# A change to a kernel

A Trainium2 kernel in Tile. Each change is traced through the code before it is run; then its result is given, and at the end why.

## The inputs

From the reference program:

~~~python
D_MODEL = 1024
BATCH = 1
SEQ = 1024
DEPTH = 1
SB_HEADS = 8
SB_HEAD_DIM = 128
SB_WIDTH = SB_HEADS * SB_HEAD_DIM
SB_BLOCK = 128
GDN_HEADS = 8
GDN_HEAD_DIM = 128
GDN_WIDTH = GDN_HEADS * GDN_HEAD_DIM
GDN_CONV = 4
GDN_CHUNK = 64
PEER_HEADS = 8
PEER_N_KEYS = 128
PEER_N_EXPERTS = PEER_N_KEYS * PEER_N_KEYS
PEER_D_KEY = 256
PEER_HALF = PEER_D_KEY // 2
PEER_TOPK = 16
PEER_TOKEN_BLOCK = 128
IN_WIDTH = 3 * SB_WIDTH + 3 * GDN_WIDTH + GDN_WIDTH + 2 * GDN_HEADS + 2 * D_MODEL
EPS = 1e-6
kernel_name = "hybrid_stickbreak_gdn_peer_block"
_drawn_inputs = setup_inputs
def setup_inputs(seed: int = 0) -> dict:
    key = jax.random.key(seed)
    ks = jax.random.split(key, 20)
    f32 = jnp.float32
    nrm = lambda k, shape, scale: jax.random.normal(k, shape, f32) * scale
    gain = lambda k, shape: 1.0 + 0.02 * jax.random.normal(k, shape, f32)
    dt = jnp.exp(jax.random.uniform(ks[7], (DEPTH, GDN_HEADS), f32, np.log(1e-3), np.log(1e-1)))
    return {
        "x": jax.random.normal(ks[0], (BATCH, SEQ, D_MODEL), f32),
        "mix_norm_w": gain(ks[1], (DEPTH, D_MODEL)),
        "w_in": nrm(ks[2], (DEPTH, D_MODEL, IN_WIDTH), D_MODEL ** -0.5),
        "sb_q_norm_w": gain(ks[3], (DEPTH, SB_HEAD_DIM)),
        "sb_k_norm_w": gain(ks[4], (DEPTH, SB_HEAD_DIM)),
        "gdn_conv_w": nrm(ks[5], (DEPTH, GDN_CONV, 3 * GDN_WIDTH), GDN_CONV ** -0.5),
        "gdn_a_log": jnp.log(jax.random.uniform(ks[6], (DEPTH, GDN_HEADS), f32, 1.0, 16.0)),
        "gdn_dt_bias": dt + jnp.log(-jnp.expm1(-dt)),
        "gdn_out_norm_w": gain(ks[8], (DEPTH, GDN_HEAD_DIM)),
        "w_branch_sb": nrm(ks[9], (DEPTH, SB_WIDTH, D_MODEL), SB_WIDTH ** -0.5),
        "w_branch_gdn": nrm(ks[10], (DEPTH, GDN_WIDTH, D_MODEL), GDN_WIDTH ** -0.5),
        "w_out": nrm(ks[11], (DEPTH, D_MODEL, D_MODEL), D_MODEL ** -0.5),
        "ffn_norm_w": gain(ks[12], (DEPTH, D_MODEL)),
        "peer_w_q": nrm(ks[13], (DEPTH, D_MODEL, PEER_HEADS * PEER_D_KEY), D_MODEL ** -0.5),
        "peer_keys1": nrm(ks[14], (DEPTH, PEER_HEADS, PEER_N_KEYS, PEER_HALF), PEER_HALF ** -0.5),
        "peer_keys2": nrm(ks[15], (DEPTH, PEER_HEADS, PEER_N_KEYS, PEER_HALF), PEER_HALF ** -0.5),
        "peer_u": nrm(ks[16], (DEPTH, PEER_N_EXPERTS, D_MODEL), D_MODEL ** -0.5),
        "peer_v": nrm(ks[17], (DEPTH, PEER_N_EXPERTS, D_MODEL), PEER_TOPK ** -0.5),
    }
def setup_inputs(seed=0):
    import zlib
    import numpy as np
    out = dict(_drawn_inputs(seed))
    spreads = {}
    factors = {'mix_norm_w': 2.896,
     'sb_q_norm_w': 7.777,
     'sb_k_norm_w': 7.49,
     'gdn_out_norm_w': 4.96,
     'ffn_norm_w': 24.874}
    for name, (base, spread) in spreads.items():
        noise = np.random.default_rng([zlib.crc32(name.encode()), seed]).standard_normal(out[name].shape)
        drawn = base * np.exp(spread * noise) if base else spread * noise
        out[name] = __import__('jax').numpy.asarray(drawn.astype(out[name].dtype))
    for name, factor in factors.items():
        out[name] = (out[name] * factor).astype(out[name].dtype)
    return out
~~~

## The kernel

This version passes the check below. Parts that the changes do not touch are left out, as marked.

~~~python
from contextlib import ExitStack, contextmanager
import numpy as np
import concourse.bass as bass
import concourse.tile as tile
from concourse import mybir
F32 = mybir.dt.float32
F32R = mybir.dt.float32r
BF16 = mybir.dt.bfloat16
I32 = mybir.dt.int32
U32 = mybir.dt.uint32
AF = mybir.ActivationFunctionType
OP = mybir.AluOpType
AX = mybir.AxisListType
PSUM = bass.MemoryType.PSUM
DRAM = bass.MemoryType.DRAM
P = 128
D = 1024
S = 1024
H = 8
TH = 512
NTB = TH // P
GT = 32
KD = D // P
CB = 256
EPS = 1e-6
PACE = dict(sb=1.1, gdn=1.8, logits=2.5, merge=4.0, out=1.5, route=1.0, table=0, dense=5.0)
NEG = -1e30
C_Q, C_K, C_V = 0, 1024, 2048
C_GQ, C_GK, C_GV, C_GZ = 3072, 4096, 5120, 6144
C_BA = 7168
C_GS, C_GG = 7184, 8208
class Block:
    def __init__(self, tc, ins, out):
        self.tc, self.nc, self.i, self.out, self.tok, self.turn = tc, tc.nc, ins, out, 0, 0
        self.rows, self.due = None, 0.0
    @contextmanager
    def later(self, n):
        self.tc.cur_priority += n
        yield
        self.tc.cur_priority -= n
    def acts(self, ins):
        self.tc.stamp_issue_order_token(ins.ins, f"acttab{self.tok}")
    def back_to_exp(self):
        self.acts(self.nc.scalar.preload_act_table_set("natural_log_exp_and_others"))
        self.tok += 1
    def split(self, hi, lo, src, scale=None):
        nc = self.nc
        if scale is None:
            nc.scalar.copy(hi, src)
            nc.vector.tensor_tensor(lo, src, hi.bitcast(F32), op=OP.subtract)
        else:
            nc.scalar.activation(hi, src, AF.Copy, scale=scale)
            nc.vector.scalar_tensor_tensor(lo, src, scale, hi.bitcast(F32), op0=OP.mult, op1=OP.subtract)
    def mm3(self, out, l, r, first, last):
        mm = self.nc.tensor.matmul
        mm(out, l[0], r[0], start=first, stop=False)
        mm(out, l[0], r[1], start=False, stop=False)
        mm(out, l[1], r[0], start=False, stop=last)
    def rsqrt(self, out, x, pool, n):
        nc = self.nc
        a = pool.tile([P, n], F32, name="rs_a")
        nc.scalar.activation(a, x, AF.Ln)
        nc.scalar.activation(a, a, AF.Exp, scale=-0.5)
        b = pool.tile([P, n], F32, name="rs_b")
        nc.vector.tensor_tensor(b, a, a, op=OP.mult)
        nc.vector.tensor_tensor(b, b, x, op=OP.mult)
        nc.vector.tensor_scalar(b, b, -0.5, 1.5, op0=OP.mult, op1=OP.add)
        nc.vector.tensor_tensor(out, a, b, op=OP.mult)
    def load_w(self, src, c0, n=CB):
        hi = self.wp.tile([P, KD, n], F32R, name="w_hi")
        lo = self.wp.tile([P, KD, n], F32R, name="w_lo")
        for k0 in range(0, KD, 4):
            raw = self.wraw.tile([P, 4, n], F32, name="w_raw")
            self.nc.sync.dma_start(raw, src[k0 * P:(k0 + 4) * P, c0:c0 + n].rearrange("(k p) n -> p k n", p=P))
            for k in range(k0, k0 + 4, 2):
                self.split(hi[:, k:k + 2], lo[:, k:k + 2], raw[:, k - k0:k - k0 + 2])
        return hi, lo
    def pzt(self, shape):
        self.turn ^= 1
        return self.pz.tile(shape, F32, name=f"pz{self.turn}")
    def proj_T(self, out, w, x, j):
        for k in range(KD):
            self.mm3(out, [a[:, k, j * P:(j + 1) * P] for a in w], [a[:, k] for a in x], k == 0, k == KD - 1)
    def proj_N(self, out, w, x, tb):
        for k in range(KD):
            self.mm3(out, [a[:, k, tb * P:(tb + 1) * P] for a in x], [a[:, k] for a in w], k == 0, k == KD - 1)
    def consts(self, cp, cg, cm, tp):
        nc, i = self.nc, self.i
        jp = tp.tile([P, P], I32, name="jp")
        nc.gpsimd.iota(jp, pattern=[[1, P]], base=0, channel_multiplier=-1)
        self.ident = cp.tile([P, P], F32, name="ident")
        nc.vector.tensor_scalar(self.ident, jp, 0.0, None, op0=OP.is_equal)
        self.identr = cm.tile([P, P], F32R, name="identr")
        nc.vector.tensor_scalar(self.identr, jp, 0.0, None, op0=OP.is_equal)
        self.strict = cm.tile([P, P], BF16, name="strict")
        nc.vector.tensor_scalar(self.strict, jp, 0.0, None, op0=OP.is_gt)
        self.tri_incl = cm.tile([P, P], F32, name="tri_incl")
        nc.vector.tensor_scalar(self.tri_incl, jp, 0.0, None, op0=OP.is_ge)
        self.negr_excl = cm.tile([P, NTB, P], F32R, name="negr_excl")
        for c in range(NTB):
            nc.vector.tensor_scalar(self.negr_excl[:, c], jp, 0.0, NEG, op0=OP.is_lt, op1=OP.mult)
        self.negr_strict = cm.tile([P, P], F32R, name="negr_strict")
        nc.vector.tensor_scalar(self.negr_strict, jp, 0.0, NEG, op0=OP.is_le, op1=OP.mult)
        self.ntri = cm.tile([P, P], F32R, name="ntri")
        nc.vector.tensor_scalar(self.ntri, jp, 0.0, -1.0, op0=OP.is_le, op1=OP.mult)
        self.nones = cm.tile([P, P], F32R, name="nones")
        nc.vector.tensor_scalar(self.nones, jp, 1000.0, -1.0, op0=OP.is_le, op1=OP.mult)
        self.ones = cm.tile([P, P], F32, name="ones")
        nc.vector.memset(self.ones, 1.0)
        pp = tp.tile([P, P], I32, name="pp")
        nc.gpsimd.iota(pp, pattern=[[0, P]], base=0, channel_multiplier=1)
        jj = tp.tile([P, P], I32, name="jj")
        nc.gpsimd.iota(jj, pattern=[[1, P]], base=0, channel_multiplier=0)
        pq = tp.tile([P, 1], I32, name="pq")
        nc.vector.tensor_copy(pq, pp[:, 0:1])
        jj0 = tp.tile([P, P], I32, name="jj0")
        nc.vector.tensor_copy(jj0, jj)
        nc.vector.tensor_tensor(pp, pp, jj, op=OP.bitwise_xor)
        self.lev = []
        for l in range(7):
            m = cm.tile([P, P], BF16, name=f"lev{l}")
            nc.vector.tensor_single_scalar(jj, pp, l, op=OP.logical_shift_right)
            nc.vector.tensor_scalar(m, jj, 1.0, -1.0, op0=OP.is_equal, op1=OP.mult)
            nc.vector.tensor_tensor(m, m, self.strict, op=OP.mult)
            self.lev.append(m)
        def col(name, src, n):
            t = cm.tile([P, n], F32, name=name)
            nc.sync.dma_start(t, src)
            return t
        self.qw = col("qw", i["sb_q_norm_w"].rearrange("o p -> p o"), 1)
        nc.vector.tensor_scalar(self.qw, self.qw, float(P) ** -0.5, None, op0=OP.mult)
        self.kw = col("kw", i["sb_k_norm_w"].rearrange("o p -> p o"), 1)
        self.gow = col("gow", i["gdn_out_norm_w"].rearrange("o p -> p o"), 1)
        self.convw = cm.tile([P, 4, 24], F32, name="convw")
        for t in range(4):
            nc.sync.dma_start(self.convw[:, t], i["gdn_conv_w"][0, t].rearrange("(k p) -> p k", p=P))
        self.dtb = cm.tile([P, H], F32, name="dtb")
        nc.sync.dma_start(self.dtb, i["gdn_dt_bias"].to_broadcast([P, H]))
        self.nega = cm.tile([P, H], F32, name="nega")
        nc.sync.dma_start(self.nega, i["gdn_a_log"].to_broadcast([P, H]))
        nc.scalar.activation(self.nega, self.nega, AF.Exp)
        nc.vector.tensor_scalar(self.nega, self.nega, -1.0, None, op0=OP.mult)
        it = tp.tile([P, 16], I32, name="it16")
        nc.gpsimd.iota(it, pattern=[[1, 16]], base=0, channel_multiplier=0)
        self.iota16 = cp.tile([P, 16], F32, name="iota16")
        nc.vector.tensor_copy(self.iota16, it)
        rows = tp.tile([P, 4], F32, name="rows")
        pf = tp.tile([P, 1], F32, name="pf")
        nc.vector.tensor_copy(pf, pq)
        for a in range(3):
            nc.vector.tensor_scalar(rows[:, a:a + 1], pf, 32.0 * a, None, op0=OP.is_ge)
        nc.vector.tensor_tensor(rows[:, 0:2], rows[:, 0:2], rows[:, 1:3], op=OP.subtract)
        pm = tp.tile([P, 1], I32, name="pm")
        nc.vector.tensor_single_scalar(pm, pq, 31, op=OP.bitwise_and)
        nc.vector.tensor_copy(pf, pm)
        it3 = tp.tile([P, GT], I32, name="it32")
        nc.gpsimd.iota(it3, pattern=[[1, GT]], base=0, channel_multiplier=0)
        self.sel = cg.tile([P, GT], F32, name="sel")
        nc.vector.tensor_copy(self.sel, it3)
        nc.vector.tensor_scalar(self.sel, self.sel, pf, None, op0=OP.is_equal)
        jc = tp.tile([P, P], F32, name="jc")
        nc.vector.tensor_scalar(jc, jj0, -64.0, None, op0=OP.add)
        self.selv = cg.tile([P, P], F32, name="selv")
        nc.vector.tensor_tensor(self.selv, jc, jc, op=OP.mult)
        nc.vector.tensor_scalar(self.selv, self.selv, rows[:, 2:3], rows[:, 1:2], op0=OP.mult, op1=OP.add)
        nc.vector.tensor_scalar(rows[:, 0:1], rows[:, 0:1], -2.0, None, op0=OP.mult)
        nc.vector.scalar_tensor_tensor(self.selv, jc, rows[:, 0:1], self.selv, op0=OP.mult, op1=OP.add)
        it2 = tp.tile([P, P], I32, name="it128")
        nc.gpsimd.iota(it2, pattern=[[1, P]], base=0, channel_multiplier=0)
        self.iota128 = cp.tile([P, P], F32, name="iota128")
        nc.vector.tensor_copy(self.iota128, it2)
        self.ef = {b: [cg.tile([P, P], F32, name=f"ef{b}_{t}") for t in range(2)] for b in self.dense_blks}
        self.gate = [(cg if b in self.ef else cp).tile([P, P], F32, name=f"gate{b}") for b in range(S // P)]
        self.expert = {b: cp.tile([P, P], I32, name=f"expert{b}") for b in range(S // P) if b not in self.ef}
        self.state = cm.tile([P, H, P], F32, name="state")
        nc.vector.memset(self.state, 0.0)
        self.halo = cm.tile([P, 24, 3], F32, name="halo")
        nc.vector.memset(self.halo, 0.0)
    def norm_in(self, half, hx, pool):
        nc = self.nc
        wrow = pool.tile([P, D], F32, name="mixw")
        nc.sync.dma_start(wrow, self.i["mix_norm_w"].to_broadcast([P, D]))
        for tb in range(NTB):
            t0 = half * TH + tb * P
            x = pool.tile([P, D], F32, name="xin", bufs=2)
            nc.sync.dma_start(x, self.i["x"][0, t0:t0 + P, :])
            self.norm_T(hx, x, wrow, tb, pool)
    def sb_qk(self, hx, pair, col):
        nc, pool = self.nc, self.pj
        w = self.load_w(self.i["w_in"][0], col + pair * CB)
        ss = pool.tile([P, NTB, 2], F32, name="qk_ss")
        junk = pool.tile([P, P], F32, name="qk_junk", bufs=1)
        nat = pool.tile([P, 2, NTB, P], F32, name="pj")
        for tb in range(NTB):
            if tb % 2 == 0:
                ps2 = self.pmm.tile([P, 2, 2, P], F32, name="mm")
            self.proj_N(ps2[:, tb % 2].rearrange("p h d -> p (h d)"), w, hx, tb)
            if tb % 2 == 1:
                nc.scalar.copy(nat[:, :, tb - 1:tb + 1].rearrange("p h t d -> p t h d"), ps2)
        for tb in range(NTB):
            for h in range(2):
                nc.scalar.activation(junk, nat[:, h, tb], AF.Square, accum_out=ss[:, tb, h:h + 1])
        ssf = ss.rearrange("p a b -> p (a b)")
        nc.vector.tensor_scalar(ssf, ssf, 1.0 / P, EPS, op0=OP.mult, op1=OP.add)
        r = pool.tile([P, NTB, 2], F32, name="qk_r")
        self.rsqrt(r.rearrange("p a b -> p (a b)"), ssf, pool, NTB * 2)
        for tb in range(NTB):
            for h in range(2):
                nc.scalar.activation(nat[:, h, tb], nat[:, h, tb], AF.Copy, scale=r[:, tb, h:h + 1])
        return nat
    def sb_qk_T(self, nat, wcol, o):
        nc = self.nc
        for h in range(2):
            ps = self.pmm.tile([P, NTB, P], F32, name="mm")
            for tb in range(NTB):
                nc.tensor.transpose(ps[:, tb], nat[:, h, tb], self.ident)
            nc.scalar.activation(o[:, h], ps.rearrange("p a b -> p (a b)"), AF.Copy, scale=wcol)
    def sb_v(self, hx, pair, v):
        w = self.load_w(self.i["w_in"][0], C_V + pair * CB)
        for tb in range(NTB):
            if tb % 2 == 0:
                ps2 = self.pmm.tile([P, 2, CB], F32, name="mm")
            self.proj_N(ps2[:, tb % 2], w, hx, tb)
            if tb % 2 == 1:
                self.nc.scalar.copy(v[:, tb - 1:tb + 1], ps2)
    def sb_attend(self, half, head, q, kts, vs):
        nc, pool, mm = self.nc, self.ch, self.nc.tensor.matmul
        nb = len(kts)
        po = self.pc.tile([P, TH], F32, name="pc")
        pc = self.pc.tile([P, TH], F32, name="pc")
        for j in reversed(range(nb)):
# ... lines 232 to 238 left out
            t = pool.tile([P, TH], F32, name="sb_t", bufs=3)
# ... lines 240 to 245 left out
            hi = pool.tile([P, TH], F32R, name="sb_hi", bufs=3)
            lo = pool.tile([P, TH], F32R, name="sb_lo", bufs=3)
# ... lines 248 to 252 left out
            a = pool.tile([P, TH], F32, name="sb_a", bufs=3)
# ... lines 254 to 260 left out
            if not last:
                mm(pc[:, c0:], self.nones, hi[:, c0:], start=first, stop=True, skip_group_check=True)
                mm(pc[:, c0:], self.nones, lo[:, c0:], start=False, stop=True, skip_group_check=True)
            self.gather("sb")
        o = pool.tile([P, TH], F32, name="sb_a", bufs=3)
        nc.scalar.copy(o, po)
        nc.sync.dma_start(self.o_sb[half][head], o)
    def sb_proj(self, half, hx, pair):
        nc = self.nc
        B = self.qkv.tile([P, 8, TH], F32, name="qkv")
# ... lines 271 to 281 left out
    def sb_pair(self, half, pair, kqv):
        nc = self.nc
        k, q, v = kqv
        for h in range(2):
            kts = [k[:, h, j * P:(j + 1) * P] for j in range(NTB)]
            vs = [v[:, j, h * P:(h + 1) * P] for j in range(NTB)]
            if half:
                ko = self.ch.tile([P, TH], F32, name="ko", bufs=2)
                nc.sync.dma_start(ko, self.k_old[pair][:, h])
                vo = self.ch.tile([P, NTB, P], F32, name="vo", bufs=2)
# ... lines 292 to 295 left out
    def mixers(self, half, hx):
        tp = lambda name, bufs: self.tc.tile_pool(name=name, bufs=bufs, reuse_waits="tile")
        with self.tc.tile_pool(name="pj", bufs=2, side="right", reuse_waits="tile") as self.pj, tp("qkv", 2) as self.qkv, \
                tp("gg", 1) as gg:
            nxt = self.sb_proj(half, hx, 0)
            with tp("sc", 2) as self.ch:
                for pair in range(H // 2):
                    cur = nxt
                    with self.later(2000):
                        if pair < H // 2 - 1:
                            nxt = self.sb_proj(half, hx, pair + 1)
                        else:
                            G = self.gdn_gates(half, hx, gg)
# ... lines 309 to 320 left out
    def gdn_gates(self, half, hx, pool):
# ... lines 322 to 324 left out
        ps = self.pmm.tile([P, TH], F32, name="mm")[0:16]
        for k in range(KD):
            self.mm3(ps, [a[:, k] for a in w], [a[:, k] for a in hx], k == 0, k == KD - 1)
        bT = self.pj.tile([P, 2 * TH], F32, name="pj")[0:16, 0:TH]
        nc.scalar.copy(bT, ps)
        ps = self.pmm.tile([P, NTB, 16], F32, name="mm")
        for tb in range(NTB):
            nc.tensor.transpose(ps[:, tb], bT[:, tb * P:(tb + 1) * P], self.ident[0:16, 0:16])
        t = lambda nm: pool.tile([P, NTB, H], F32, name=nm)
# ... lines 334 to 344 left out
        ps2 = self.pmm.tile([P, 2, n], F32, name="mm")
        nc.tensor.matmul(ps2[:, 0], self.tri_incl, f(g), start=True, stop=True)
        nc.tensor.matmul(ps2[:, 1], self.ones, f(g), start=True, stop=True)
        G = {"beta": beta}
# ... lines 349 to 358 left out
    def gdn_proj(self, half, hx, pair):
        nc, pool = self.nc, self.pj
        B = self.qkv.tile([P, 8, TH], F32, name="qkv")
        for n, col in enumerate((C_GQ, C_GK, C_GV, C_GZ)):
            w = self.load_w(self.i["w_in"][0], col + pair * CB)
            for h in range(2):
                ps = self.pmm.tile([P, TH], F32, name="mm")
# ... lines 366 to 369 left out
                else:
                    blk = n * H + pair * 2 + h
                    x = pool.tile([P, 2 * TH], F32, name="pj")[:, 0:3 + TH]
# ... lines 373 to 382 left out
    def gdn_head(self, half, head, G, r):
# ... lines 384 to 388 left out
        W = lambda nm, **kw: pool.tile([P, NTB, P], F32, name=nm, **kw)
        pg = lambda: self.pz.tile([P, NTB, P], F32, name=f"pz{head % 2}")
# ... lines 391 to 397 left out
        T = lambda nm: pool.tile([P, NTB], F32, name=nm)
        nrm = pool.tile([P, 8], F32, name="g_nrm")
# ... lines 400 to 417 left out
        MT = W("g_MT")
        for c in range(NTB):
            nc.vector.scalar_tensor_tensor(MT[:, c], pk[:, c], br2[:, c:c + 1], dec[:, c], op0=OP.mult, op1=OP.mult)
        M = W("g_M")
# ... lines 422 to 425 left out
        TT, TN = W("g_TT"), W("g_TN")
# ... lines 427 to 429 left out
        to = o3(TT)
        nc.vector.tensor_tensor(to, o3(MT), odd(self.lev[0])[:, None].to_broadcast([P, NTB, P // 2]), op=OP.mult)
        nc.vector.tensor_tensor(to, to, odd(self.ident)[:, None].to_broadcast([P, NTB, P // 2]), op=OP.add)
        X = MT[:, 0:2].rearrange("p c d -> p (c d)").rearrange("p (c d) -> p c d", c=NTB)
        for l in range(1, 7):
# ... lines 435 to 451 left out
            nc.vector.tensor_tensor(to, cmp(p6), to, op=OP.add)
            self.gather("gdn")
        pq = pg()
        for c in range(NTB):
# ... lines 456 to 471 left out
        for c in range(NTB):
            ps = self.pc.tile([P, 2, P], F32, name="pc")
            mm(ps[:, 0], tb_sl(kT, c), St, start=True, stop=True)
            mm(ps[:, 1], tb_sl(qT, c), St, start=True, stop=True)
            R = pool.tile([P, P], F32, name="g_R")
            nc.vector.scalar_tensor_tensor(R, ps[:, 0], col("neg_eg", c), vn[:, c], op0=OP.mult, op1=OP.add)
            o1 = pool.tile([P, P], F32, name="g_o1")
            nc.scalar.activation(o1, ps[:, 1], AF.Copy, scale=col("eg", c))
            ps = self.pc.tile([P, P], F32, name="pc")
            mm(ps, TT[:, c], R, start=True, stop=True)
            u = pool.tile([P, P], F32, name="g_u")
            nc.scalar.activation(u, ps, AF.Copy, scale=br2[:, c:c + 1])
            ps = self.pc.tile([P, 2, P], F32, name="pc")
# ... lines 485 to 487 left out
            nc.vector.tensor_tensor(o[:, c], ps[:, 1], o1, op=OP.add)
            self.gather("gdn")
        m = T("g_m")
        jk = pool.tile([P, P], F32, name="g_o1")
# ... lines 492 to 505 left out
    def gate_logits(self, half, hx):
        nc = self.nc
        for br, gcol in enumerate((C_GS, C_GG)):
            for c in range(D // CB):
                w = self.load_w(self.i["w_in"][0], gcol + c * CB)
                for j in range(2):
                    ps = self.pmm.tile([P, TH], F32, name="mm")
                    self.proj_T(ps, w, hx, j)
                    y = self.pj.tile([P, 2 * TH], F32, name="pj")[:, 0:TH]
                    nc.scalar.copy(y, ps)
                    nc.sync.dma_start(self.gl_d[half][br][c * 2 + j], y)
                    self.gather("logits")
    def merge(self, half, mg, pool):
        nc = self.nc
        part = pool.tile([P, KD, TH], F32, name="part")
        for br, (osrc, wname) in enumerate(((self.o_sb, "w_branch_sb"), (self.o_gdn, "w_branch_gdn"))):
            o = [pool.tile([P, KD, TH], F32R, name=f"o{a}") for a in range(2)]
            for h in range(H):
                raw = pool.tile([P, TH], F32, name="o_raw", bufs=3)
                nc.sync.dma_start(raw, osrc[half][h])
                self.split(o[0][:, h], o[1][:, h], raw)
            for c in range(D // CB):
                wb = self.load_w(self.i[wname][0], c * CB)
                for j in range(2):
                    k = c * 2 + j
                    th = pool.tile([P, TH], F32, name="th", bufs=4)
                    nc.sync.dma_start(th, self.gl_d[half][br][k])
                    self.acts(nc.scalar.activation(th, th, AF.Sigmoid))
                    pb = self.pmm.tile([P, TH], F32, name="mm")
# ... lines 535 to 537 left out
                    else:
                        nc.vector.tensor_tensor(th, pb, th, op=OP.mult)
                        nc.vector.tensor_tensor(th, th, part[:, k], op=OP.add)
                        self.split(mg[0][:, k], mg[1][:, k], th)
                    self.gather("merge")
            self.back_to_exp()
    def out_proj(self, half, mg, x2):
# ... lines 545 to 548 left out
        for c in range(D // CB):
            w = self.load_w(self.i["w_out"][0], c * CB)
            for tb in range(NTB):
                if tb % 2 == 0:
                    ps2 = self.pmm.tile([P, 2, CB], F32, name="mm")
# ... lines 554 to 557 left out
    def keys_T(self, kp):
        nc = self.nc
        kt = kp.tile([P, H, 2, P], F32, name="kt")
        for t, nm in enumerate(("peer_keys1", "peer_keys2")):
            raw = kp.tile([P, H, P], F32, name="kraw", bufs=2)
            nc.sync.dma_start(raw, self.i[nm][0].rearrange("h n d -> n h d"))
            for h0 in range(0, H, 4):
                ps = self.pzt([P, 4, P])
                for h in range(4):
                    nc.tensor.transpose(ps[:, h], raw[:, h0 + h], self.ident)
                nc.scalar.copy(kt[:, h0:h0 + 4, t], ps)
        nc.sync.dma_start(self.keys_d, kt)
    def ffn_norm(self, half, x2, hx, pool):
        nc = self.nc
        wrow = pool.tile([P, D], F32, name="ffnw")
        nc.sync.dma_start(wrow, self.i["ffn_norm_w"].to_broadcast([P, D]))
        for tb in range(NTB):
            h2 = self.norm_T(hx, x2[:, tb], wrow, tb, pool)
            nc.sync.dma_start(self.h2_d[half * NTB + tb], h2)
            nc.sync.dma_start(self.x2_d[half * NTB + tb], x2[:, tb])
            if half * NTB + tb in self.hd_d:
                for a in range(2):
                    nc.sync.dma_start(self.hd_d[tb][a], hx[a][:, :, tb * P:(tb + 1) * P].bitcast(F32))
    def norm_T(self, hx, x, wrow, tb, pool):
        nc = self.nc
        h = pool.tile([P, D], F32, name="n_h", bufs=2)
        ss = pool.tile([P, 1], F32, name="n_ss", bufs=2)
        nc.scalar.activation(h, x, AF.Square, accum_out=ss)
        nc.vector.tensor_scalar(ss, ss, 1.0 / D, EPS, op0=OP.mult, op1=OP.add)
        r = pool.tile([P, 1], F32, name="n_r", bufs=2)
# ... lines 588 to 595 left out
    def top16(self, v, ix, s):
        nc = self.nc
        nc.vector.max(v[:, 0:8], s)
        nc.vector.max_index(ix[:, 0:8], v[:, 0:8], s)
        nc.vector.match_replace(s, v[:, 0:8], s, -3.0e38)
        nc.vector.max(v[:, 8:16], s)
        nc.vector.max_index(ix[:, 8:16], v[:, 8:16], s)
    def route(self, half, hx, pool):
        nc, mm = self.nc, self.nc.tensor.matmul
        K = 16
        v = [self.rb.tile([P, 2, H, K], F32, name="r_v", bufs=4) for _ in range(NTB)]
        ix = [self.rb.tile([P, 2, H, K], U32, name="r_ix", bufs=4) for _ in range(NTB)]
        for h in range(H):
            w = self.load_w(self.i["peer_w_q"][0], h * CB)
            q = []
            for t in range(2):
                ps = self.pmm.tile([P, TH], F32, name="mm")
                self.proj_T(ps, w, hx, t)
                qt = pool.tile([P, TH], F32, name="r_q", bufs=3)
                nc.scalar.copy(qt, ps)
                q.append(qt)
            for tb in range(0, NTB, 2):
# ... lines 618 to 622 left out
                s = pool.tile([P, 2, 2, P], F32, name="r_s", bufs=2)
                nc.scalar.copy(s, ps)
                for u in range(2):
                    for t in range(2):
                        self.top16(v[tb + u][:, t, h], ix[tb + u][:, t, h], s[:, u, t])
                self.gather("route")
        return [lambda tb=tb: self.route_block(half, tb, v[tb], ix[tb]) for tb in range(NTB)]
    def route_block(self, half, tb, v, ix):
        nc = self.nc
        K = 16
# ... lines 633 to 635 left out
        cand = pool.tile([P, H, P], F32, name="r_scr")[:, :, 0:112]
# ... lines 637 to 642 left out
        cv = pool.tile(B3, F32, name="r_cv")
        c = pool.tile(B3, U32, name="r_c")
# ... lines 645 to 649 left out
        gs = pool.tile([P, H], F32, name="r_gs")
# ... lines 651 to 653 left out
        T = lambda nm, dt=F32: pool.tile(B3, dt, name=nm)
# ... lines 655 to 662 left out
        tab = pool.tile([P, 2, H, K], F32, name="r_tab")
# ... lines 664 to 666 left out
        HH = H // 2
        B4 = [P, HH, K, K]
        e = []
        for t in range(2):
            et = T(f"r_f{'ab'[t]}")
            for h0 in (0, HH):
                hs = slice(h0, h0 + HH)
                oh = pool.tile([P, D], F32, name="r_scr").rearrange("p (h k j) -> p h k j", h=HH, k=K)
# ... lines 675 to 685 left out
    def gate_consts(self, pool):
        nc = self.nc
        self.R = pool.tile([P, GT, P], F32R, name="gt_R")
        nc.vector.tensor_tensor(self.R, self.sel[:, :, None].to_broadcast([P, GT, P]),
                                self.selv[:, None, :].to_broadcast([P, GT, P]), op=OP.mult)
        self.L = [pool.tile([P, P], F32R, name=f"gt_L{a}") for a in range(2)]
        for L in self.L:
            nc.vector.tensor_scalar(L, self.iota128, 0.0, 1.0, op0=OP.mult, op1=OP.add)
    def gate_table(self, n, blk, pool):
# ... lines 695 to 698 left out
        tr = pool.tile([P, 3, P], F32, name="gt_tr", bufs=2)
        nc.scalar.copy(tr[:, 0:2], ps)
        nc.vector.tensor_scalar(tr[:, 2], tr[:, 1], -1.0, None, op0=OP.mult)
        er = pool.tile([P, 2, P], F32R, name="gt_er", bufs=2)
        nc.vector.tensor_scalar(er[:, 0], self.ef[blk][1], -64.0, None, op0=OP.add)
        nc.vector.tensor_tensor(er[:, 1], er[:, 0].bitcast(F32), er[:, 0].bitcast(F32), op=OP.mult)
        R = 8
        for c in range(P // GT):
            L = self.L[c % 2]
            for a in range(2):
                nc.sync.dma_start(L[a * GT:(a + 1) * GT].bitcast(F32), er[c * GT:(c + 1) * GT, a].bitcast(F32))
            stg = pool.tile([P, P, GT], F32, name="gt_stg", bufs=2)
            for t0 in range(0, GT, R):
                t1 = c * GT + t0
                B = [P, R, P]
                o1 = pool.tile(B, F32, name="gt_o1", bufs=3)
                nc.vector.tensor_tensor(o1, self.iota128[:, None, :].to_broadcast(B),
                                        tr[:, 0, t1:t1 + R, None].to_broadcast(B), op=OP.is_equal)
                o2 = pool.tile(B, F32, name="gt_o2", bufs=3)
                gated = t1 // R % 2 == 0
                for u0 in range(0, R, 4):
                    pd = self.pz.tile([P, 4, P], F32, name="pz1")
# ... lines 721 to 730 left out
                for u0 in range(0, R, 4):
                    pg = self.pc.tile([P, 4, P], F32, name="pc")
                    for u in range(u0, u0 + 4):
                        mm(pg[:, u - u0], o2[:, u], o1[:, u], start=True, stop=True)
                    nc.scalar.copy(stg[:, :, t0 + u0:t0 + u0 + 4], pg.rearrange("p t e -> p e t"))
                self.gather("table")
            nc.sync.dma_start(self.g_d[(n * P + c * GT) // GT], stg)
    def dense(self, hx, blks, G, routes, gctx):
        nc, mm = self.nc, self.nc.tensor.matmul
        nb = len(blks)
        W = nb * P
        x0 = TH - W
        NE1 = P
        GQ = 4
        LEAD, SL, PRE, NA, AB, VB, GB = 6, 0, 8, 8, 10, 6, 1
        U, V = self.i["peer_u"][0], self.i["peer_v"][0]
        with ExitStack() as ctx:
            pool = lambda *a, **k: ctx.enter_context(self.tc.tile_pool(*a, reuse_waits="tile", **k))
            up = pool(name="up", bufs=2)
            def prep(e1):
                raw = up.tile([P, D], F32, name="u_raw")
                nc.sync.dma_start(raw, U[e1 * P:(e1 + 1) * P, :])
                ut = [up.tile([P, KD, P], F32R, name=f"ut{a}") for a in range(2)]
                for k0 in range(0, KD, 4):
                    ps = self.pz.tile([P, 4, P], F32, name="pz0")
                    for k in range(4):
                        nc.tensor.transpose(ps[:, k], raw[:, (k0 + k) * P:(k0 + k + 1) * P], self.ident)
                    self.split(ut[0][:, k0:k0 + 4], ut[1][:, k0:k0 + 4], ps)
                return ut
            uts, acts, A, gts, Vs = [prep(0)], [], [], [], []
            def scores():
# ... lines 762 to 765 left out
                ps = self.pmm.tile([P, W], F32, name="mm")
# ... lines 767 to 771 left out
                act = up.tile([P, W], F32, name="u_act", bufs=NA)
                nc.scalar.activation(act, ps, AF.Gelu)
                acts.append(act)
            def weigh(vp):
                e1 = len(A)
                act = acts[e1]
                if e1 % GQ == 0:
                    gts.append(vp.tile([P, W // GT, GQ, GT], F32, name="d_g", bufs=GB))
# ... lines 780 to 785 left out
                a2 = [vp.tile([P, W], F32R, name=f"d_a{a}", bufs=AB) for a in range(2)]
                self.split(a2[0], a2[1], act)
                A.append(a2)
            def values(vp):
                k = len(Vs)
                e1, dh = k // (2 * G) * G + k % G, k // G % 2
                raw = up.tile([P, 2, 512], F32, name="v_raw")
                nc.sync.dma_start(raw, V[e1 * P:(e1 + 2) * P, dh * 512:dh * 512 + 512].rearrange("(q p) d -> p q d", p=P))
                v2 = [vp.tile([P, 2, 512], F32R, name=f"d_v{a}", bufs=VB // 2) for a in range(2)]
                self.split(v2[0], v2[1], raw)
                Vs.extend([[a[:, q] for a in v2] for q in range(2)])
# ... lines 797 to 799 left out
            with self.tc.tile_pool(name="gt", bufs=1, reuse_waits="tile") as gt:
# ... lines 801 to 813 left out
            acc = vp.tile([P, nb, D], F32, name="d_acc", bufs=1)
# ... lines 815 to 820 left out
            for k in range(2 * NE1):
                g, dh, q = k // (2 * G), k // G % 2, k % G
                if q == 0:
                    ps = [self.pc.tile([P, 512], F32, name="pc") if n % 2 else self.pz.tile([P, 512], F32, name="pz1")
# ... lines 825 to 833 left out
                if k % 2 == 1:
                    if len(acts) < min(NE1, k // 2 + 1 + LEAD + SL):
                        scores()
                    if len(A) < NE1:
                        weigh(vp)
                    self.gather("dense")
                    if len(Vs) < 2 * NE1:
                        values(vp)
# ... lines 842 to 844 left out
    def gather_rows(self, blks):
# ... lines 846 to 849 left out
        for blk in blks:
            h2 = self.gp.tile([P, D], F32, name="gb_h2", bufs=1)
            nc.sync.dma_start(h2, self.h2_d[blk])
            act = self.gp.tile([P, n], F32, name="gb_act")
            ix = self.expert[blk]
            acc = None
            for p in range(2 * n):
                if p == n:
# ... lines 858 to 860 left out
                    acc = self.gp.tile([P, D], F32, name="gb_h2", bufs=1)
# ... lines 862 to 864 left out
                r = pool.tile([P, D], F32, name=name, bufs=1)
# ... lines 866 to 872 left out
                if self.anchor is not None:
                    self.tc.add_manual_dep(i.ins, self.anchor.name, mybir.DependencyInfo(
# ... lines 875 to 878 left out
    def gather(self, phase=None):
        if self.rows is None:
            return
        if phase is None:
# ... lines 883 to 885 left out
            return
        self.due += PACE[phase]
        ins = self.nc.cur_bb.bb.instructions
        self.anchor = next(i for i in reversed(ins) if i.engine == mybir.EngineType.DVE)
# ... lines 890 to 893 left out
    def half(self, half, hx, new_h, st, x2_in):
        nc, tc = self.nc, self.tc
        tp = lambda name, **k: tc.tile_pool(name=name, bufs=1, reuse_waits="tile", **k)
        if x2_in is None:
            self.mixers(half, hx)
            with tp("mo") as mo:
                mg = new_h()
                self.merge(half, mg, mo)
        hb = st.enter_context(tp("hb"))
        with tp("rt") as rt:
            with tp("fn") as fn:
                x2 = fn.tile([P, NTB, D], F32, name="x2")
                self.keysT = rt.tile([P, H, 2, P], F32, name="keysT")
# ... lines 907 to 911 left out
                hf = [hb.tile([P, KD, TH], F32R, name=f"hf{a}") for a in range(2)]
                self.ffn_norm(half, x2, hf, fn)
            with tp("rq") as rq:
                routes = self.route(half, hf, rq)
                if half == 0 and x2_in is None:
                    with tp("nin") as nin:
# ... lines 918 to 920 left out
def block_kernel(tc, ins, out, x2_in=None, dense_blks=(2, 3, 6, 7), G=8):
# ... lines 922 to 924 left out
    with ExitStack() as ctx:
        pool = lambda *a, **k: ctx.enter_context(tc.tile_pool(*a, **k))
        b.acts(nc.scalar.preload_act_table_set("natural_log_exp_and_others"))
        dr = pool(name="dram", bufs=1, space=DRAM)
        b.o_sb = [[dr.tile([P, TH], F32, name=f"osb{a}_{h}") for h in range(H)] for a in range(2)]
        b.o_gdn = [[dr.tile([P, TH], F32, name=f"ogd{a}_{h}") for h in range(H)] for a in range(2)]
        b.k_old = [dr.tile([P, 2, TH], F32, name=f"kold{h}") for h in range(H // 2)]
        b.v_old = [dr.tile([P, NTB, CB], F32, name=f"vold{h}") for h in range(H // 2)]
        b.gl_d = [[[dr.tile([P, TH], F32, name=f"gl{a}{c}_{h}") for h in range(KD)] for c in range(2)] for a in range(2)]
        b.hd_d = {n: [dr.tile([P, KD, P], F32, name=f"hd{n}_{a}") for a in range(2)] for n in b.dense_blks if n < NTB}
        b.g_d = dr.tile([len(b.dense_blks) * P // GT, P, P, GT], F32, name="g_d")
        b.h2_d = [dr.tile([P, D], F32, name=f"h2d{a}") for a in range(S // P)]
        b.x2_d = [dr.tile([P, D], F32, name=f"x2d{a}") for a in range(S // P)]
        b.keys_d = dr.tile([P, H, 2, P], F32, name="keys_d")
# ... lines 939 to 944 left out
        cg = gctx.enter_context(tc.tile_pool(name="cg", bufs=1, side="right"))
        b.rb = gctx.enter_context(tc.tile_pool(name="rb", bufs=1, side="right"))
        with ExitStack() as rctx:
            right = lambda name, bufs: rctx.enter_context(tc.tile_pool(name=name, bufs=bufs, side="right"))
# ... lines 949 to 952 left out
            new_h = lambda: [hp.tile([P, KD, TH], F32R, name=f"h{a}") for a in range(2)]
            with tc.tile_pool(name="ctmp", bufs=1) as tp:
# ... lines 955 to 967 left out
            hf, hx, routes = b.half(1, hx, new_h, ctx, x2_in)
        b.dense(hf, b.dense_blks, G, routes, gctx)
        b.gather()
_INS = ("x", "mix_norm_w", "w_in", "sb_q_norm_w", "sb_k_norm_w", "gdn_conv_w", "gdn_a_log", "gdn_dt_bias",
        "gdn_out_norm_w", "w_branch_sb", "w_branch_gdn", "w_out", "ffn_norm_w", "peer_w_q", "peer_keys1",
        "peer_keys2", "peer_u", "peer_v")
def kernel(**inputs):
# ... lines 975 to 978 left out
    for name in _INS:
        a = np.ascontiguousarray(inputs[name])
        arrays[name] = a
        ins[name] = nc.dram_tensor(name, a.shape, mybir.dt.from_np(a.dtype), kind="ExternalInput").ap()
    out = nc.dram_tensor("out", (1, S, D), F32, kind="ExternalOutput").ap()
# ... lines 984 to 987 left out
~~~

## The check

Each version is built for the chip and then run in the instruction-level simulator with its race detector on. The run must end, and the outputs must be finite and agree with the reference within bounds. A version can fail by a data race, a semaphore race, a deadlock, NaN or inf, wrong values, a read of memory that it has not written, or a refusal by the build. The simulator fills memory that was never written with NaN and refuses most reads of bytes that still belong to an earlier tile. Tile gives a tile its slot at its first write; tiles of one tag take their slots in the order in which the code first writes them, while other ready work may be reordered; a deadlock over slots is found when the kernel is built. The race detector takes semaphore waits and drains, with what follows from them, as order. Queue order serves between TensorE's matmuls and transposes, except in the row-tile case below; on another engine it does not order a compute instruction's write after an earlier compute instruction's read, whatever the distance. It also counts as data races, when nothing orders them, two engines on one PSUM bank and 32-partition quadrant, reads included; two matmuls from different row tiles of one tiling mode into one bank and quadrant; and two Pool instructions in which different Q7 cores both read or both write the same 16 partitions, the cores being counted from each operand's start partition. A wait on an engine's compute instruction covers its earlier compute instructions. Most reads of SBUF or PSUM bytes last written under another tensor's name are refused, padding included.

## Change 1, to the kernel above

~~~diff
--- before.py
+++ after.py
@@ -23,7 +23,7 @@
 KD = D // P
 CB = 256
 EPS = 1e-6
-PACE = dict(sb=1.1, gdn=1.8, logits=2.5, merge=4.0, out=1.5, route=1.0, table=0, dense=5.0)
+PACE = dict(sb=1.4, gdn=1.6, logits=2.5, merge=4.0, out=1.5, route=1.0, table=0, dense=5.3)
 NEG = -1e30
 C_Q, C_K, C_V = 0, 1024, 2048
 C_GQ, C_GK, C_GV, C_GZ = 3072, 4096, 5120, 6144
~~~

### Trace

1. The diff has one hunk, the `PACE` dict: `sb` 1.1 to 1.4, `gdn` 1.8 to 1.6, `dense` 5.0 to 5.3. The other phases stay. The only visible consumer is `self.due += PACE[phase]` in `gather`. No tile, tag, shape, bank, pool or operand changes directly. What moves is where the row steps of `gather_rows` are traced among the other instructions.

2. Which calls count? `if self.rows is None: return` makes `gather` inert until rows exist. The assignment of `rows` is left out. The sensible reading, with gathered blocks 0, 1, 4, 5 (those outside `dense_blks=(2, 3, 6, 7)`), is that rows start after half 0. Each block runs `for p in range(2 * n)`. The line defining `n` is left out; eight heads of 16 experts give n = 128, so 256 rows per block, 1024 in all.

3. Count of half 1. In `sb_attend`, `for j in reversed(range(nb))` with nb = 8 for 8 heads gives 64 calls: 70.4 before, 89.6 after. In `gdn_head`, `range(1, 7)` gives 6 calls and `for c in range(NTB)` gives 4, so 80 calls for 8 heads: 144 before, 128 after. The sum of both is 214.4 before and 217.6 after.

4. Unchanged parts: `logits` 2*4*2 = 16 calls, 40; `merge` 16 calls, 64; `route` 8*2 = 16 calls, 16. The `out` call lies in left-out lines; 8 or 16 calls give 12 or 24. At the start of `dense` the total is about 346 to 358 before, 350 to 362 after.

5. Can a row of block 4 be traced before its `expert4` or `h2_d[4]` is written? Block 4 begins at row 512. With at most 362 rows due at the end of half 1, that row is reached about 150 rows into `dense`, and `table=0` adds none. `h2_d[4]` is written by `ffn_norm` in half 1, before that. The expert indices come from `route_block`, called through `routes`, whose calling lines in `dense` are left out. Row 512 needs about (512-350)/5.3 = 31 dense calls, against (512-346)/5.0 = 33 before. Two calls earlier is a small move; the closures of `routes` are passed into `dense`, and lines 801 to 820 stand between the pool opening and the main loop. The `gather("dense")` call printed is in that main loop; whether routing is finished before it is not printed.

6. Does the dense phase now run out of rows? `for k in range(2 * NE1)` with `if k % 2 == 1` gives 128 calls. Before: 640, total 986 to 998. After: 678.4, total about 1028 to 1040, over 1024. First trip: about 5 rows; middle trip, call 64: 350 + 339 = 689, block 4; the last three or fewer calls can find the iterator empty. The lines that advance it (890 to 893) are left out, so whether an empty iterator is tolerated stays unseen. The final `b.gather()` would then have nothing left, and `block_kernel` calls it regardless, with a drain branch for `phase is None`.

7. Does the anchor close a cycle? `next(i for i in reversed(ins) if i.engine == mybir.EngineType.DVE)` picks an instruction already traced, and `add_manual_dep(i.ins, self.anchor.name, ...)` ties a row to that earlier one. Every such edge points backward in trace order, as the data dependencies do, so a moved row makes no cycle of this edge and data dependencies.

8. Slots: rows use `self.gp` with tags `gb_h2`, `gb_act`, and `r` with `bufs=1`. Their order among themselves is the iterator's order, which pacing does not alter. Reuse waits for an earlier row's reader, which is earlier in the trace too. No other printed code uses these tags. SBUF bytes do not grow.

9. Activation tables: the `p == n` branch, partly left out, probably applies an activation. Row 128 falls in `gdn` both ways: (128-70.4)/1.8 = call 32, now (128-89.6)/1.6 = call 24. Row 384 falls in `dense` both ways. The phase with stamped Sigmoids in `merge` spans rows 254 to 318 before, 258 to 322 after, with neither 128 nor 384 inside. The block boundary at row 256 moves from the beginning of `merge` to just before it; it loads `h2_d[1]`, written in half 0.

10. Weighing: data and order of every row stay as they were, and Tile derives waits from the traced accesses. The riskiest point is the exhausted iterator near the last dense calls, with the earlier first row of block 4 second, closed by the count of 31 dense calls. No certain fault follows, so the forecast is a pass.

Verdict before the run: it passes the check (chance of passing: 90 in 100).

### Result

The version passed the check.

## Why change 1 passed

A near version read memory that it had not written, or went out of bounds:

~~~text
RuntimeError: Attempt to read data for sbuf tensor expert4_314 (id: 62) accessed memory that's uninitialized
~~~

From that version to this one:

~~~diff
--- before.py
+++ after.py
@@ -24,5 +24,5 @@
 CB = 256
 EPS = 1e-6
-PACE = dict(sb=2, gdn=3, logits=4, merge=5.0, out=3, route=2.0, table=1, dense=5.1)
+PACE = dict(sb=1.4, gdn=1.6, logits=2.5, merge=4.0, out=1.5, route=1.0, table=0, dense=5.3)
 NEG = -1e30
 C_Q, C_K, C_V = 0, 1024, 2048
~~~

`gather` adds `PACE[phase]` to `self.due` and emits row steps of `gather_rows` at that point of the program. Rows of a block read `ix = self.expert[blk]`, so that block's routing must already be traced. The order of blocks is likely 0, 1, 4, 5, at 2n = 256 rows each (n is in a left-out line, taken as 128), so block 4 starts at row 512.

Half 1 makes 64 `sb`, 80 `gdn`, 16 `logits`, 16 `merge` and 16 `route` calls. Here they give 89.6 + 128 + 40 + 64 + 16 = 337.6, and 8 or 16 `out` calls add 12 or 24. Row 512 is therefore reached only about 29 to 31 calls into the loop of `dense`, with `table=0` adding none before it.

In the near version the same calls give 128 + 240 + 64 + 80 = 512 by the end of `merge`, and `out=3` and `route=2.0` carry it on. Block 4's rows are then traced before half 1's routing has filled its indices. The message names exactly that tile: `expert4_314`, uninitialized. The rule comes from the message and the stated check, which refuses a read of memory never written. Tile derives waits from accesses already traced and cannot supply a writer that comes later.

On a chip. No chip run of this version is shown, and a pass in the simulator leaves that open.

The trace in hindsight. The forecast was right. Step 5 decided it, on the counts of steps 3 and 4: 350 to 362 rows at the start of `dense`, against block 4's first row at 512. Recounting gives 349.6 to 361.6, and 1028 to 1040 by the end of `dense`. Step 8 goes beyond the printed code: it lists `r` with the tags of `self.gp`, but the line is `r = pool.tile([P, D], F32, name=name, bufs=1)`, and `pool` and `name` are set in left-out lines. Step 2's n = 128 and its start after half 0, the 8 or 16 `out` calls, and step 9's activation at `p == n` rest on left-out lines. Step 5 left open whether routing finishes before the loop of `dense`, and step 6 whether an exhausted iterator is tolerated; the pass shows that neither fails here. Step 10 placed the exhausted iterator above block 4's first row, yet the near run broke at the latter.

To carry over. When a pacing constant moves the point where interleaved reads are traced, sum calls times pace up to the phase that writes each block's indices, and compare the sum with that block's first row.
